# A change to a kernel

A Trainium2 kernel in Tile. Each change is traced through the code before it is run; then its result is given, and at the end why.

## The inputs

From the reference program:

~~~python
D_MODEL = 1024
BATCH = 1
SEQ = 512
DEPTH = 1
HEAD_DIM = 64
N_DIFF_HEADS = (D_MODEL // 2) // (2 * HEAD_DIM)
N_DIL_HEADS = (D_MODEL // 2) // HEAD_DIM
DIFF_WIDTH = N_DIFF_HEADS * 2 * HEAD_DIM
DIL_WIDTH = N_DIL_HEADS * HEAD_DIM
MIX_WIDTH = DIFF_WIDTH + DIL_WIDTH
D_FF = 256 * ((8 * D_MODEL // 3 + 255) // 256)
DILATED_CONFIGS = ((128, 1), (512, 4), (2048, 16))
NUM_BUCKETS = 32
MAX_DISTANCE = 2048
N_BIAS_COLS = 2 * N_DIFF_HEADS + N_DIL_HEADS
Q_BLOCK = 128
EPS = 1e-6
kernel_name = 'hybrid_diffattn_dilated_macaron'
_drawn_inputs = setup_inputs
def setup_inputs(seed: int = 0) -> dict:
    key = jax.random.key(seed)
    ks = jax.random.split(key, 20)
    f32 = jnp.float32
    nrm = lambda k, shape, scale: jax.random.normal(k, shape, f32) * scale
    gain = lambda k, shape: 1.0 + 0.05 * jax.random.normal(k, shape, f32)
    return {
        'x': jax.random.normal(ks[0], (BATCH, SEQ, D_MODEL), f32),
        'ffn1_norm': gain(ks[1], (DEPTH, D_MODEL)),
        'ffn1_w_gate': nrm(ks[2], (DEPTH, D_MODEL, D_FF), D_MODEL ** -0.5),
        'ffn1_w_up': nrm(ks[3], (DEPTH, D_MODEL, D_FF), D_MODEL ** -0.5),
        'ffn1_w_down': nrm(ks[4], (DEPTH, D_FF, D_MODEL), D_FF ** -0.5),
        'mix_norm': gain(ks[5], (DEPTH, D_MODEL)),
        'w_in': nrm(ks[6], (DEPTH, D_MODEL, 3 * MIX_WIDTH), D_MODEL ** -0.5),
        'lambda_q1': nrm(ks[7], (DEPTH, HEAD_DIM), 0.1),
        'lambda_k1': nrm(ks[8], (DEPTH, HEAD_DIM), 0.1),
        'lambda_q2': nrm(ks[9], (DEPTH, HEAD_DIM), 0.1),
        'lambda_k2': nrm(ks[10], (DEPTH, HEAD_DIM), 0.1),
        'subln_gain': gain(ks[11], (DEPTH, 2 * HEAD_DIM)),
        'w_out': nrm(ks[12], (DEPTH, MIX_WIDTH, D_MODEL), MIX_WIDTH ** -0.5),
        'ffn2_norm': gain(ks[13], (DEPTH, D_MODEL)),
        'ffn2_w_gate': nrm(ks[14], (DEPTH, D_MODEL, D_FF), D_MODEL ** -0.5),
        'ffn2_w_up': nrm(ks[15], (DEPTH, D_MODEL, D_FF), D_MODEL ** -0.5),
        'ffn2_w_down': nrm(ks[16], (DEPTH, D_FF, D_MODEL), D_FF ** -0.5),
        'rel_bias': nrm(ks[17], (NUM_BUCKETS, N_BIAS_COLS), 0.3),
        'final_norm': gain(ks[18], (D_MODEL,)),
    }
def setup_inputs(seed=0):
    import zlib
    import numpy as np
    out = dict(_drawn_inputs(seed))
    spreads = {}
    factors = {'lambda_k1': 25.056,
     'lambda_q2': 27.944,
     'lambda_k2': 42.028,
     'ffn2_norm': 3.125,
     'lambda_q1': 8.0,
     'mix_norm': 3.91}
    for name, (base, spread) in spreads.items():
        noise = np.random.default_rng([zlib.crc32(name.encode()), seed]).standard_normal(out[name].shape)
        drawn = base * np.exp(spread * noise) if base else spread * noise
        out[name] = __import__('jax').numpy.asarray(drawn.astype(out[name].dtype))
    for name, factor in factors.items():
        out[name] = (out[name] * factor).astype(out[name].dtype)
    return out
~~~

## The kernel

This version passes the check below. Parts that the changes do not touch are left out, as marked.

~~~python
# ... lines 1 to 3 stand in the diff
import concourse.bacc as _bacc
import concourse.bass as bass
import concourse.tile as _tile
from concourse import mybir
from concourse._compat import with_exitstack
from concourse.bass_utils import run_bass_kernel_spmd as _run
from concourse.masks import make_identity
F32 = mybir.dt.float32
F32R = mybir.dt.float32r
# ... lines 13 to 16 left out
P = 128
S = 512
D = 1024
FF = 2816
KD = D // P
JF = FF // P
HD = 64
NQ = S // P
EPS = 1e-6
LAM0 = 0.8 - 0.6 * math.exp(-0.3 * 0)
NB = 32
MAXD = 2048
RL = 640
BIG = 1.0e30
LAM_MAX = 1.0e30
WARM = 7
# ... lines 33 to 53 stand in the diff
    def slot(i, nm, dt=F32):
        return sl.tile([P, S], dt, tag=f"slot{i}", name=nm)
    def mm_bank(nm):
        return pp.tile([P, S], F32, tag="mm", name=nm, bufs=4)
    cp.tile([P, 96], F32, tag="pad", name="pad")
    xh = [cp.tile([P, S], F32R, tag=f"xh{k}", name=f"xh{k}") for k in range(KD)]
    xl = [cp.tile([P, S], F32R, tag=f"xl{k}", name=f"xl{k}") for k in range(KD)]
    sq = cp.tile([P, S], F32, tag="sq", name="sq")
    ones_m = cp.tile([P, P], F32, tag="ones", name="ones_m")
    ident = cp.tile([P, P], F32, tag="ident", name="ident")
    x = [None] + [cp.tile([P, S], F32, tag=f"x{k}", name=f"x{k}")[:] for k in range(1, KD)]
# ... lines 65 to 81 stand in the diff
        T.matmul(po, wh, mh, start=first, stop=False, skip_group_check=on)
        T.matmul(po, wh, ml, start=False, stop=False, skip_group_check=on)
        T.matmul(po, wl, mh, start=False, stop=last, skip_group_check=on)
    def gain(norm, k):
        return sm[:, norm * KD + k:norm * KD + k + 1]
    def split_x(k, norm, h, l, both=False):
        g = gain(norm, k)
        if both:
            A.activation(h[:, :256], x[k][:, :256], AF.Copy, scale=g)
            V.tensor_scalar_mul(h[:, 256:], x[k][:, 256:], g)
        else:
            A.activation(h[:], x[k], AF.Copy, scale=g)
        V.scalar_tensor_tensor(l[:], x[k], g, h[:].bitcast(F32), op0=ALU.mult, op1=ALU.subtract)
# ... lines 95 to 97 left out
    def square_x(k):
        if k == 0:
            A.activation(sq[:], x[k], AF.Square)
        else:
            t = tp.tile([P, S], F32, tag="ob", name=f"sqt{k}")
            A.activation(t[:], x[k], AF.Square)
            G.tensor_tensor(sq[:], sq[:], t[:], op=ALU.add)
# ... lines 105 to 121 left out
    def rstd(nm, res):
        def means():
            ps = pp.tile([P, S], F32, tag="s", name=f"st_{nm}", bufs=2)
            for i in range(NQ):
                T.matmul(ps[:, i:i + 1], sq[:, i * P:(i + 1) * P], ones_d[:, 0:1],
                         start=True, stop=True)
            v = sp.tile([P, NQ], F32, tag="nv", name=f"nv_{nm}")
            V.tensor_scalar_add(v[:], ps[:, :NQ], EPS)
            y = rsqrt_small(v[:], NQ, nm)
            col = res["col"] = sp.tile([P, NQ], F32, tag="rcol", name=f"rcol_{nm}")
            V.tensor_copy(col[:], y)
            dg = res["dg"] = tp.tile([P, S], F32, tag="ptb", name=f"dg_{nm}")
            for i in range(NQ):
                V.tensor_scalar_mul(dg[:, i * P:(i + 1) * P], ident[:], col[:, i:i + 1])
        def spread():
            pb = pp.tile([P, S], F32, tag="s", name=f"bc_{nm}", bufs=2)
            T.matmul(pb[:], ones_m[:], res["dg"][:], start=True, stop=True)
# ... lines 139 to 145 stand in the diff
        def activated(j, t):
            h = ah[j] = slot(j, f"ah{nm}{j}", F32R)
            l = al[j] = slot(JF + j, f"al{nm}{j}", F32R)
            A.copy(h[:], t[:])
            V.tensor_tensor(l[:], t[:], h[:].bitcast(F32), op=ALU.subtract)
        def gate(j, pg, pu):
            t1 = tp.tile([P, S], F32, tag="ptb", name=f"t1{nm}{j}")
            if j < n0:
                bc = res["bc"]
                V.tensor_tensor(t1[:], pg[:], bc[:], op=ALU.mult)
                A.activation(t1[:], t1[:], AF.Silu)
                t2 = tp.tile([P, S], F32, tag="ob", name=f"t2{nm}{j}")
# ... lines 158 to 163 left out
        def normed_x(p):
            for k in (2 * p, 2 * p + 1):
                n = slot(8 + k, f"nx{nm}{k}")
                nx.append(n)
                V.scalar_tensor_tensor(n[:], x[k], gain(norm, k), res["bc"][:],
                                       op0=ALU.mult, op1=ALU.mult)
# ... lines 170 to 176 stand in the diff
            tl.extend(t[:, :4 * HS] for t in rows)
            th.extend(more[:, 4 * p * HS:4 * (p + 1) * HS] for p in range(3))
            th.append([t[:, 4 * HS:] for t in rows])
        def normed_t(p):
            if p == 0:
# ... lines 182 to 191 stand in the diff
                    A.copy(th[p][:, c], t[:])
                    V.tensor_tensor(tl[p][:, c], t[:], th[p][:, c].bitcast(F32), op=ALU.subtract)
                else:
                    for q, u in enumerate((u0, u1)):
                        h = th[p][2 * i + q]
# ... lines 197 to 283 stand in the diff
            else:
                pg = mm_bank(f"pg{nm}{j}")
                pu = mm_bank(f"pu{nm}{j}")
            for hf in range(2):
                wh, wl = get_w(wgu[j, hf], f"gu{nm}{j}_{hf}")
                for kk in range(4):
                    k = hf * 4 + kk
                    for c, pt in ((0, pg), (1, pu)):
                        o = kk * 256 + c * P
                        mm3(pt[:], wh[:, o:o + P], wl[:, o:o + P], mv[0][k][:], mv[1][k][:],
                            k == 0, k == KD - 1)
                    if (j, k) in hooks:
# ... lines 296 to 326 stand in the diff
    one = sp.tile([P, 1], F32, tag="one", name="one", bufs=1)
    A.copy(one[:], ones_d[:])
    warm = pp.tile([P, S], F32, tag="s", name="warm", bufs=2)
    for i in range(WARM):
# ... lines 331 to 333 left out
    early = early_x("a")
    def add_square(k):
        V.tensor_tensor(sq[:], sq[:], sqts[k][:], op=ALU.add)
# ... lines 337 to 344 stand in the diff
                    nc.sync.dma_start(x0[:], xs)
                else:
                    nc.sync.dma_start(x[k], xT[(k - 1) * P:k * P, :])
# ... lines 348 to 360 left out
                for j in range(2):
                    for c in range(2):
                        o = kk * 512 + (2 * j + c) * P
                        mm3(heads[j][c][:], h[:, o:o + P], l[:, o:o + P],
                            early[0][k][:], early[1][k][:], k == 0, k == KD - 1)
        add_square(KD - 1)
# ... lines 367 to 379 stand in the diff
            T.matmul(pb[:16, :320], rb[:], oh[:, c0:c0 + 320], start=True, stop=True)
            V.tensor_tensor(bv[:, c0:c0 + 320], ac[:, c0:c0 + 320], pb[:16, :320],
                            op=ALU.subtract)
        nc.gpsimd.dma_start(dt_[:], bv)
# ... lines 384 to 386 left out
        nc.sync.dma_start(b[:], bass.AP(tensor=ap.tensor, offset=ap.offset,
                                        ap=[[1, P], [1, S]]))
        return b
# ... lines 390 to 399 stand in the diff
    V.tensor_tensor(lp, lt[:, 0:2, :], lt[:, 2:4, :], op=ALU.mult)
    ls = sp.tile([P, 2], F32, tag="lme", name="ls", bufs=1)
    V.reduce_sum(ls[:], lp, axis=AX.X)
# ... lines 403 to 423 left out
    at = {}
    def put(t, rank, f, *a):
        at.setdefault(t, []).append((rank, f, a))
    units, chunks = [], []
    held = {}
# ... lines 429 to 432 left out
    def load(n):
        if n < len(units) and n not in loaded:
            loaded[n] = load_w(*units[n])
            ready[n] = loaded[n][1:]
    def high(n, c):
        raw, h, l = loaded[n]
        A.copy(h[:, c:c + 512], raw[:, c:c + 512])
    def low(n, c):
        raw, h, l = loaded[n]
        V.tensor_tensor(l[:, c:c + 512], raw[:, c:c + 512], h[:, c:c + 512].bitcast(F32),
                        op=ALU.subtract)
    def prep(n, now=False):
# ... lines 445 to 460 left out
        st = {}
# ... lines 462 to 487 left out
        st = {}
# ... lines 489 to 548 left out
        st = {}
# ... lines 550 to 587 left out
            ptb = tp.tile([P, S], F32, tag="ptb", name=f"ptb{u}{m}{i}", bufs=2)
# ... lines 589 to 600 left out
            ob_ = tp.tile([P, S], F32, tag="ob", name=f"ob{u}")
# ... lines 602 to 614 left out
        def scale(a=0, b=NQ):
# ... lines 616 to 680 left out
        wh, wl = ready[wo_units[m]]
# ... lines 682 to 694 left out
    means, spread = rstd("n2", held)
# ... lines 696 to 702 left out
    with tc.manual_schedule(engines={mybir.EngineType.PE, mybir.EngineType.DVE,
                                     mybir.EngineType.Activation}):
# ... lines 705 to 728 left out
    early = early_x("b")
# ... lines 730 to 734 left out
    for m in range(WO, KD):
        if m > WO:
            prep(wo_units[m], True)
# ... lines 738 to 815 stand in the diff
    n = np.maximum(n, 0)
    ex = NB // 2
    nf = np.maximum(n, 1).astype(np.float32)
# ... lines 819 to 822 left out
def _shape_constants():
# ... lines 824 to 826 left out
    onehot = ((np.arange(NB)[:, None] == b[None, :]) & ok[None, :]).astype(np.float32)
    mult = ((d <= 128) * 1 + (d % 4 == 0) * 1 + (d % 16 == 0) * 1) * ok
    addc = np.zeros((16, RL), np.float32)
# ... lines 830 to 832 left out
def kernel(x, ffn1_norm, ffn1_w_gate, ffn1_w_up, ffn1_w_down, mix_norm, w_in,
# ... lines 834 to 836 left out
    def pair_tiles(l, r):
        n = l.shape[1] // P
        t = np.stack([a(l).reshape(2, 4, P, n, P), a(r).reshape(2, 4, P, n, P)], axis=0)
        return np.ascontiguousarray(t.transpose(4, 1, 3, 2, 0, 5)).reshape(n, 2, P, 1024)
    def col_tiles(w):
        k = w.shape[0] // P
# ... lines 843 to 852 stand in the diff
                              .transpose(0, 4, 1, 3, 2, 5)).reshape(4, 2, P, 1024)
    gcol = lambda g: a(g).reshape(KD, P).T
    smalls = np.concatenate([gcol(ffn1_norm), gcol(mix_norm), gcol(ffn2_norm), gcol(final_norm),
                             a(subln_gain).reshape(P, 1)], axis=1)
    lams = np.concatenate([a(lambda_q1), a(lambda_q2), a(lambda_k1), a(lambda_k2)], axis=1)
    xT = a(x[0]).T
    onehot, addc = _shape_constants()
    wgu1 = pair_tiles(a(ffn1_w_gate[0]), a(ffn1_w_up[0]))
    wf = wgu1[:2].reshape(2, 2, P, 2, 2, 256).transpose(1, 3, 2, 4, 0, 5).reshape(4, P, 1024)
    arrays = {
        "xs": np.ascontiguousarray(np.concatenate([xT[:P], smalls], axis=1)),
        "xT": np.ascontiguousarray(xT[P:]),
# ... lines 865 to 877 stand in the diff
        "addc": addc,
    }
    nc = _bacc.Bacc("TRN2", target_bir_lowering=False, num_devices=1,
                    dynamic_dma_scratch_size=4096)
    args = [nc.dram_tensor(n + "_dram", arrays[n].shape, mybir.dt.from_np(arrays[n].dtype),
                           kind="ExternalInput").ap() for n in _INS]
    args.append(nc.dram_tensor("out_0_dram", _OUT_SHAPE, F32, kind="ExternalOutput").ap())
# ... lines 885 to 888 left out
~~~

## The check

Each version is built for the chip and then run in the instruction-level simulator with its race detector on. The run must end, and the outputs must be finite and agree with the reference within bounds. A version can fail by a data race, a semaphore race, a deadlock, NaN or inf, wrong values, a read of memory that it has not written, or a refusal by the build. The simulator fills memory that was never written with NaN and refuses most reads of bytes that still belong to an earlier tile. Tile gives a tile its slot at its first write; tiles of one tag take their slots in the order in which the code first writes them, while other ready work may be reordered; a deadlock over slots is found when the kernel is built.

## Change 1, to the kernel above

~~~diff
--- before.py
+++ after.py
@@ -1,3 +1,4 @@
+import heapq
 import math
 from contextlib import ExitStack
 import numpy as np
@@ -33,21 +34,30 @@
 DIRECT = (0, 7)
 EARLY = (5, 3)
 PAIRED = (6, 4)
+PLAIN = 6
+SEVEN = (("a11", "w", "b11"), ("s3", "z", "t3"), ("s2", "x", "t2"), ("a12", "w", "b21"),
+         ("s1", "y", "t1"), ("a22", "x", "t4"), ("s4", "y", "b22"))
+LAST_SEVEN = SEVEN[:4] + (SEVEN[5], SEVEN[4], SEVEN[6])
+PAIR_SLOTS = ((6, 7, 16, 17, 18, 19, 20), (28, 29, 30, 31, 32, 33, 21),
+              (34, 35, 36, 37, 38, 39, 40), (41, 42, 12, 13, 43, 14, 15))
+GROUP_SUMS = (((8, 9), (10, 11), (8, 9), (10, 11)), ((8, 9), (10, 11), (0, 1), (2, 3)))
+STEP, PLAIN_STEP = 1410, 4080
 HS = S // 2
+ODD = 8
 F32_MAX = 3.4028234e38
 PSUM = bass.MemoryType.PSUM
 DRAM = bass.MemoryType.DRAM
 OFF = [0, 128, 384, 768]
 @with_exitstack
-def tile_macaron(ctx: ExitStack, tc, xs, xT, wf, wgu1, wst1, wd1, wqk, wv, wo, wgu2, wst2, wd2,
-                 lams, relb, onehot, addc, out):
+def tile_macaron(ctx: ExitStack, tc, xs, xT, wf, wgu1, wst1, wd1, wdg1, wqk, wv, wo, wgu2, wst2, wd2,
+                 wdg2, lams, relb, onehot, addc, out):
     nc = tc.nc
     V, A, G, T = nc.vector, nc.scalar, nc.gpsimd, nc.tensor
     ctx.enter_context(tc.manual_schedule(engines={mybir.EngineType.PE}))
     cp = ctx.enter_context(tc.tile_pool(name="cp", bufs=1))
     sl = ctx.enter_context(tc.tile_pool(name="sl", bufs=1))
+    tp = ctx.enter_context(tc.tile_pool(name="tp", bufs=2))
     wp = ctx.enter_context(tc.tile_pool(name="wp", bufs=3))
-    tp = ctx.enter_context(tc.tile_pool(name="tp", bufs=2))
     sp = ctx.enter_context(tc.tile_pool(name="sp", bufs=4))
     pp = ctx.enter_context(tc.tile_pool(name="pp", bufs=4, space=PSUM))
     dp = ctx.enter_context(tc.tile_pool(name="dp", bufs=1, space=DRAM))
@@ -65,17 +75,21 @@
     x0 = sp.tile([P, S + 4 * KD + 1], F32, tag="x0", name="x0", bufs=1)
     sm = x0[:, S:]
     x[0] = x0[:, :S]
-    def load_w(src, nm, n=1024):
+    w_all = wp.tile([P, 6 * 1024 + ODD], F32R, tag="w", name="w", bufs=1)
+    w_used = [0]
+    def w_place(shift=0):
+        o = w_used[0] % 3 * 1024 + shift
+        w_used[0] += 1
+        return w_all[:, o:o + 1024], w_all[:, 3072 + o:4096 + o]
+    def load_w(src, nm, n=1024, shift=0):
         raw = wp.tile([P, 1024], F32, tag="raw", name=f"raw_{nm}")
         nc.sync.dma_start(raw[:, :n], src)
-        h = wp.tile([P, 1024], F32R, tag="wh", name=f"wh_{nm}")
-        l = wp.tile([P, 1024], F32R, tag="wl", name=f"wl_{nm}")
-        return raw, h, l
+        return (raw, *w_place(shift))
     def split_w(raw, h, l, a, b):
         A.copy(h[:, a:b], raw[:, a:b])
         V.tensor_tensor(l[:, a:b], raw[:, a:b], h[:, a:b].bitcast(F32), op=ALU.subtract)
-    def get_w(src, nm, n=1024):
-        raw, h, l = load_w(src, nm, n)
+    def get_w(src, nm, n=1024, shift=0):
+        raw, h, l = load_w(src, nm, n, shift)
         split_w(raw, h, l, 0, n)
         return h, l
     def mm3(po, wh, wl, mh, ml, first, last, on=False):
@@ -139,7 +153,8 @@
             bc = res["bc"] = cp.tile([P, S], F32, tag="rbc", name=f"rbc_{nm}")
             V.tensor_copy(bc[:], pb[:])
         return means, spread
-    def ffn(wgu, wst, wd, n0, n1, norm, early, res, nm, hooks, first=None, last_halves=None):
+    def ffn(wgu, wst, wd, wdg, n0, n1, norm, early, res, nm, hooks, ended, first=None,
+            bias=None, last=None):
         eh, el = early
         ah, al, due = [None] * JF, [None] * JF, []
         nx, th, tl = [], [], []
@@ -170,7 +185,6 @@
                 A.copy(xh[k][:], n[:])
                 V.tensor_tensor(xl[k][:], n[:], xh[k][:].bitcast(F32), op=ALU.subtract)
         def t_places():
-            tp.tile([P, 8], F32, tag="odd", name=f"odd{nm}", bufs=1)
             rows = [tp.tile([P, 5 * HS], F32R, tag=f"pr{p % 2}", name=f"tt{nm}{p}")
                     for p in range(4)]
             more = tp.tile([P, 12 * HS], F32R, tag="tx", name=f"tx{nm}", bufs=1)
@@ -182,10 +196,12 @@
                 t_places()
             t0, t1 = nx[2 * p], nx[2 * p + 1]
             u0, u1 = slice(0, HS), slice(HS, S)
-            V.tensor_tensor(t0[:, u0], t0[:, u1], t0[:, u0], op=ALU.subtract)
+            V.tensor_tensor(t0[:, u0], t0[:, u0], t0[:, u1], op=ALU.subtract)
             V.tensor_tensor(t0[:, u1], t1[:, u1], t0[:, u1], op=ALU.subtract)
-            V.tensor_tensor(t1[:, u1], t1[:, u1], t0[:, u0], op=ALU.subtract)
-            V.tensor_tensor(t1[:, u0], t1[:, u0], t1[:, u1], op=ALU.subtract)
+            V.scalar_tensor_tensor(t1[:, u1], t1[:, u1], -1.0, t0[:, u0],
+                                   op0=ALU.mult, op1=ALU.subtract)
+            V.scalar_tensor_tensor(t1[:, u0], t1[:, u1], -1.0, t1[:, u0],
+                                   op0=ALU.mult, op1=ALU.subtract)
             for i, t in enumerate((t0, t1)):
                 c = slice(i * S, (i + 1) * S)
                 if p < 3:
@@ -197,87 +213,314 @@
                         A.copy(h, t[:, u])
                         V.tensor_tensor(tl[p][:, i * S + q * HS:i * S + (q + 1) * HS], t[:, u],
                                         h.bitcast(F32), op=ALU.subtract)
-        def block(k, half):
-            c = slice(half * HS, (half + 1) * HS)
-            return xh[k][:, c], xl[k][:, c]
-        def pair(j):
-            src = [wst[j + i - n1] for i in range(2)]
-            ups = [up(j + i, src[i][1]) for i in range(2)] if j == n1 else []
-            (r0, h0, l0), (r1, h1, l1) = [load_w(src[i][0], f"sg{nm}{j + i}") for i in range(2)]
-            u0, u1 = slice(0, 512), slice(512, 1024)
-            h2, l2, h3, l3 = [wp.tile([P, 1024], F32R, tag=t, name=f"{t}_{i}{nm}{j}")
-                              for i in (2, 3) for t in ("wh", "wl")]
-            s1 = tp.tile([P, S], F32, tag="ob", name=f"s1{nm}{j}")
-            s2 = tp.tile([P, S], F32, tag="ob", name=f"s2{nm}{j}")
-            def split(t, h, l):
-                A.copy(h, t)
-                V.tensor_tensor(l, t, h.bitcast(F32), op=ALU.subtract)
-                return h, l
-            a11 = split(r0[:, u0], h0[:, u0], l0[:, u0])
-            V.tensor_tensor(s1[:], r1[:, u0], r1[:, u1], op=ALU.add)
-            V.tensor_tensor(s2[:], s1[:], r0[:, u0], op=ALU.subtract)
-            w2 = split(s2[:], h0[:, u1], l0[:, u1])
-            w1 = split(s1[:], h1[:, u0], l1[:, u0])
-            V.tensor_tensor(r1[:, u0], r0[:, u0], r1[:, u0], op=ALU.subtract)
-            w3 = split(r1[:, u0], h1[:, u1], l1[:, u1])
-            a12 = split(r0[:, u1], h2[:, u0], l2[:, u0])
-            V.tensor_tensor(s2[:], r0[:, u1], s2[:], op=ALU.subtract)
-            a22 = split(r1[:, u1], h2[:, u1], l2[:, u1])
-            w4 = split(s2[:], h3[:, u0], l3[:, u0])
-            pa, pb, pc, pd = [mm_bank(f"p{c}{nm}{j}")[:, :HS] for c in "wxyz"]
-            def product(po, w, mv, first, last):
-                for p in range(4):
-                    o = slice(p * P, (p + 1) * P)
-                    mm3(po, w[0][:, o], w[1][:, o], *mv(p), first and p == 0, last and p == 3, not first)
-            def b(i, half):
-                return lambda p: block(2 * p + i, half)
-            def t(i):
-                c = slice(i * HS, (i + 1) * HS)
-                return lambda p: (th[p][i] if p == 3 else th[p][:, c], tl[p][:, c])
-            g0 = tp.tile([P, S], F32, tag="ptb", name=f"g0{nm}{j}")
-            g1 = tp.tile([P, S], F32, tag="ptb", name=f"g1{nm}{j}")
-            w = sq[:, :HS] if (j // 2) % 2 else sq[:, HS:]
-            left, right = slice(0, HS), slice(HS, S)
-            product(pa, a11, b(0, 0), True, True)
-            A.copy(w, pa)
-            product(pb, w2, t(3), True, True)
-            V.tensor_tensor(w, pb, w, op=ALU.add)
-            product(pc, w1, t(0), True, True)
-            product(pd, w3, t(1), True, True)
-            V.tensor_tensor(g1[:, right], pd, w, op=ALU.add)
-            V.tensor_tensor(g1[:, right], pc, g1[:, right], op=ALU.add)
-            product(pa, a12, b(1, 0), False, True)
-            A.activation(g0[:, left], pa, AF.Silu)
-            product(pd, a22, t(2), False, True)
-            V.tensor_tensor(g1[:, left], pd, w, op=ALU.add)
-            A.activation(g1[:], g1[:], AF.Silu)
-            product(pc, w4, b(1, 1), False, True)
-            V.tensor_tensor(g0[:, right], pc, w, op=ALU.add)
-            A.activation(g0[:, right], g0[:, right], AF.Silu)
-            for i, g in enumerate((g0, g1)):
-                pu = ups[i] if ups else up(j + i, src[i][1])
-                V.tensor_tensor(g[:], pu[:], g[:], op=ALU.mult)
-                activated(j + i, g)
-        def up(j, src):
-            wh, wl = get_w(src, f"su{nm}{j}")
-            pu = pp.tile([P, S], F32, tag="t", name=f"pu{nm}{j}", bufs=2)
+        def up(j):
+            wh, wl = up_w[j]
+            pu = ups[j] = pp.tile([P, S], F32, tag="t", name=f"pu{nm}{j}", bufs=2)
             for k in range(KD):
-                o = slice(k * P, (k + 1) * P)
+                o = k // 2 * P + k % 2 * 4 * P
+                o = slice(o, o + P)
                 mm3(pu[:], wh[:, o], wl[:, o], xh[k][:], xl[k][:], k == 0, k == KD - 1)
-                prepared(j, k)
-            return pu
+                yield k
+        def up_weights(j):
+            up_w[j] = get_w(wst[j - n1][1], f"su{nm}{j}")
+        ups, up_w = {}, {}
+        left, right = slice(0, HS), slice(HS, S)
+        units = [("g", n1)]
+        for j in range(n1 + 2, PLAIN + 8, 2):
+            units += [("g", j), ("u", j)]
+        units += [("p", m) for m in range(5)] + [("d", 0, m) for m in range(0, KD, 2)]
+        for j in range(PLAIN + 8, JF, 2):
+            units += [("g", j), ("u", j)]
+        units += [("p", m) for m in range(5, KD)] + [("d", 1, m) for m in range(0, KD, 2)]
+        ops, begin, starts, now = [], {}, [], 0
+        for u in units:
+            begin[u] = len(ops)
+            seven = LAST_SEVEN if last is not None and u == units[-1] else SEVEN
+            for o in (("p",),) if u[0] == "p" else seven:
+                ops.append((u, o))
+                starts.append(now)
+                now += PLAIN_STEP if u[0] == "p" else STEP
+        starts.append(now)
+        def rows(u):
+            if u[0] == "d":
+                return wdg[u[1], u[2]], wdg[u[1], u[2] + 1]
+            return [wst[u[1] + i - n1][int(u[0] == "u")] for i in range(2)]
+        def sum_slots(u):
+            if u[0] == "d":
+                return GROUP_SUMS[u[1]][u[2] // 2]
+            if u == units[0]:
+                return PAIR_SLOTS[0][:2]
+            if u[1] == PLAIN + 8:
+                return GROUP_SUMS[0][u[0] == "u"]
+            o = 2 if u[0] == "g" else 4
+            return PAIR_SLOTS[(u[1] - PLAIN) // 2 % 4][o:o + 2]
+        sums, raws, second, made, half, g, hs = {}, {}, {}, {}, [], {}, {}
+        def weight_sums(u):
+            r0, r1 = rows(u)
+            a11, a21, a22 = r0[:, :512], r1[:, :512], r1[:, 512:]
+            sums[u] = []
+            for i, (a, b) in enumerate(((a21, a22), (a11, a21))):
+                t = slot(sum_slots(u)[i], f"s{2 * i + 1}{nm}{'_'.join(map(str, u))}")
+                nc.sync.dma_start(t[:], a)
+                nc.gpsimd.dma_start(t[:], b, accum_op=ALU.add)
+                sums[u].append(t)
+        def load(u):
+            raws[u] = []
+            whole = [wd[u[1]]] if u[0] == "p" else [rows(u)[0], rows(u)[1][:, 512:]]
+            for a in whole:
+                t = wp.tile([P, 1024], F32, tag="raw", name=f"raw{len(raws[u])}{nm}{u[0]}")
+                nc.sync.dma_start(t[:, :a.shape[-1]], a)
+                raws[u].append(t)
+        def source(t):
+            u, o = ops[t]
+            r0 = raws[u][0]
+            if o[0] == "p":
+                return r0[:, :PLAIN * P]
+            return {"a11": r0[:, :512], "a12": r0[:, 512:], "a22": raws[u][-1][:, :512],
+                    "s1": sums[u][0][:], "s3": sums[u][1][:], "s2": second.get(u),
+                    "s4": second.get(u)}[o[0]]
+        def total(t):
+            u, o = ops[t]
+            r0 = raws[u][0]
+            if o[0] == "s2":
+                s2 = second[u] = tp.tile([P, S], F32, tag="ob", name=f"s2{nm}{t}")[:]
+                V.tensor_tensor(s2, sums[u][0][:], r0[:, :512], op=ALU.add)
+            else:
+                V.tensor_tensor(second[u], r0[:, 512:], second[u], op=ALU.add)
+        def high(t):
+            u, o = ops[t]
+            if o[0] == "p":
+                half.clear()
+                h, l = w_place()
+                made[t] = h[:, :PLAIN * P], l[:, :PLAIN * P]
+            else:
+                if not half:
+                    h, l = w_place(ODD)
+                    half.extend([(h[:, :512], l[:, :512]), (h[:, 512:], l[:, 512:])])
+                    if t and ops[t - 1][1][0] == "p":
+                        half.pop(0)
+                made[t] = half.pop(0)
+            A.copy(made[t][0], source(t))
+        def low(t):
+            h, l = made[t]
+            V.tensor_tensor(l, source(t), h.bitcast(F32), op=ALU.subtract)
+        def moving(u, block):
+            if u[0] == "d":
+                return [hs[PLAIN + 8 * u[1] + 2 * p][block] for p in range(4)]
+            if block[0] == "b":
+                k, c = int(block[1]) - 1, (left, right)[int(block[2]) - 1]
+                return [(xh[2 * p + k][:, c], xl[2 * p + k][:, c]) for p in range(4)]
+            i = ("t1", "t3", "t4", "t2").index(block)
+            c = slice(i * HS, (i + 1) * HS)
+            return [(th[p][i] if p == 3 else th[p][:, c], tl[p][:, c]) for p in range(4)]
+        events, count = [], [0]
+        def at(time, rank, f, *a):
+            count[0] += 1
+            heapq.heappush(events, (time, rank, count[0], f, a))
+        def put(time, f, *a):
+            at(time, 0, f, *a)
+        def run(until):
+            while events and events[0][0] <= until:
+                _, _, _, f, a = heapq.heappop(events)
+                f(*a)
+        def add(o, a, b):
+            V.tensor_tensor(o, a, b, op=ALU.add)
+        def mul(o, a, b):
+            V.tensor_tensor(o, a, b, op=ALU.mult)
+        def less(o, a, b):
+            V.tensor_tensor(o, a, b, op=ALU.subtract)
+        def stt(o, a, f, b, op1):
+            V.scalar_tensor_tensor(o, a, f, b, op0=ALU.mult, op1=op1)
+        def product(t):
+            u, o = ops[t]
+            h, l = made.pop(t)
+            if o[0] == "p":
+                m = u[1]
+                po = mm_bank(f"pd{nm}{m}")
+                for k in range(PLAIN):
+                    c = slice(k * P, (k + 1) * P)
+                    mm3(po[:], h[:, c], l[:, c], ah[k][:], al[k][:], k == 0, k == PLAIN - 1)
+                put(starts[t + 1], stt, x[m], po[:], 0.5, x[m], ALU.add)
+                return
+            if t == begin[u]:
+                made[u] = {}
+                for b, tag in zip("wxyz", bank_tags(u)):
+                    made[u][b] = pp.tile([P, S], F32, tag=tag, name=f"p{b}{u[0]}{nm}{t}",
+                                         bufs=4 if tag == "mm" else 2)[:, :HS]
+            banks = made[u]
+            seeded = o[0] not in ("a11", "s3")
+            for p, mv in enumerate(moving(u, o[2])):
+                c = slice(p * P, (p + 1) * P)
+                mm3(banks[o[1]], h[:, c], l[:, c], *mv, not seeded and p == 0, p == 3, seeded)
+            if o[0] == "a11":
+                put(starts[t + 1], A.copy, banks["x"], banks["w"])
+            elif o[0] == "s2":
+                put(starts[t + 1], A.copy, banks["y"], banks["x"])
+            elif u[0] == "d":
+                down_step(starts[t + 1], u, o[0], banks)
+            else:
+                pair_step(starts[t + 1], u, o[0], banks)
+        def bank_tags(u):
+            seq = [v for v in units if v[0] != "p"]
+            n = seq.index(u)
+            return ("mm",) * 4 if n == 0 or n % 2 else ("s", "t", "t", "s")
+        def pair_step(t, u, o, banks):
+            j = u[1]
+            pw, px, py, pz = (banks[b] for b in "wxyz")
+            p7 = (sq if u[0] == "u" else res["bc"])[:, left]
+            if o == "s3":
+                put(t, A.copy, p7, pz)
+            elif u[0] == "g":
+                if o == "a12":
+                    g[j] = [tp.tile([P, S], F32, tag="ptb", name=f"g{r}{nm}{j}") for r in range(2)]
+                    put(t, A.activation, g[j][0][:, left], pw, AF.Silu)
+                g0, g1 = g[j]
+                if o == "s1":
+                    put(t, add, g1[:, right], py, p7)
+                elif o == "a22":
+                    put(t, add, g1[:, left], px, p7)
+                    put(t + STEP, lambda: A.activation(g1[:], g1[:], AF.Silu, scale=-1.0))
+                elif o == "s4":
+                    put(t, A.activation, g0[:, right], py, AF.Silu)
+                    if j == n1:
+                        for r in (1, 0):
+                            put(t + (2 - r) * STEP, mul, g[j][r][:], ups[j + r][:], g[j][r][:])
+                        kept(j, t + STEP, t + 2 * STEP, t + 2 * STEP)
+            else:
+                g0, g1 = g[j]
+                if o == "a12":
+                    put(t, mul, g0[:, left], pw, g0[:, left])
+                elif o == "s1":
+                    put(t, add, sq[:, right], py, p7)
+                elif o == "a22":
+                    put(t, add, sq[:, left], px, p7)
+                    put(t, stt, g1[:], sq[:], -1.0, g1[:], ALU.mult)
+                elif o == "s4":
+                    put(t, mul, g0[:, right], py, g0[:, right])
+                    kept(j, t - STEP, t - 3 * STEP, t)
+        def kept(j, t1, t0, t2):
+            g0, g1 = g[j]
+            def cast(o, a):
+                A.copy(o, a)
+            def rest(o, a, h):
+                V.tensor_tensor(o, a, h.bitcast(F32), op=ALU.subtract)
+            def parts(t, h, l, a):
+                put(t, cast, h, a)
+                put(t + STEP, rest, l, a, h)
+            if j < PLAIN:
+                for r, t in ((1, t1), (0, t2)):
+                    h = ah[j + r] = slot(j + r, f"ah{nm}{j + r}", F32R)
+                    l = al[j + r] = slot(JF + j + r, f"al{nm}{j + r}", F32R)
+                    parts(t + STEP, h[:], l[:], g[j][r][:])
+                return
+            places = [lambda n=n, i=i: slot(i, f"h{n}{nm}{j}", F32R)
+                      for n, i in enumerate(PAIR_SLOTS[(j - PLAIN) // 2 % 4])]
+            t = {}
+            def b11():
+                t["b"] = places[0]()
+                A.copy(t["b"][:, left], g0[:, left])
+            def b2():
+                t["h2"] = places[1]()
+                A.copy(t["h2"][:], g1[:])
+            def b2_rest():
+                t["l2"] = places[2]()
+                rest(t["l2"][:], g1[:], t["h2"][:])
+            def t0_parts():
+                t["h0"] = places[3]()
+                A.copy(t["h0"][:], g0[:])
+            def t0_rest():
+                t["l0"] = places[4]()
+                rest(t["l0"][:], g0[:], t["h0"][:])
+            def t1_parts():
+                t["h1"] = places[5]()
+                A.copy(t["h1"][:], g1[:])
+            def t1_rest():
+                t["l1"] = places[6]()
+                rest(t["l1"][:], g1[:], t["h1"][:])
+                b = hs[j] = {"b11": (t["b"][:, left], t["b"][:, right])}
+                for n, i, c in (("b21", 2, left), ("b22", 2, right), ("t1", 0, left),
+                                ("t3", 0, right), ("t4", 1, left), ("t2", 1, right)):
+                    b[n] = t[f"h{i}"][:, c], t[f"l{i}"][:, c]
+            put(t0 + STEP, b11)
+            put(t0 + 2 * STEP, lambda: rest(t["b"][:, right], g0[:, left], t["b"][:, left]))
+            put(t1 + STEP, b2)
+            n = max(t1, t2) + STEP
+            put(n, b2_rest)
+            put(n, less, g0[:, left], g0[:, left], g0[:, right])
+            put(n, less, g0[:, right], g1[:, right], g0[:, right])
+            put(n + STEP, t0_parts)
+            put(n + STEP, stt, g1[:, right], g1[:, right], -1.0, g0[:, left], ALU.subtract)
+            put(n + STEP, stt, g1[:, left], g1[:, right], -1.0, g1[:, left], ALU.subtract)
+            put(n + 2 * STEP, t0_rest)
+            put(n + 2 * STEP, t1_parts)
+            put(n + 3 * STEP, t1_rest)
+        def down_step(t, u, o, banks):
+            _, group, m = u
+            pw, px, py, pz = (banks[b] for b in "wxyz")
+            p7 = res["bc"][:, left]
+            x0_, x1_ = x[m], x[m + 1]
+            if o == "s3":
+                put(t, A.copy, p7, pz)
+                for c in (left, right):
+                    put(t + STEP, stt, x1_[:, c], p7, -0.5, x1_[:, c], ALU.add)
+            elif o == "a12":
+                put(t, stt, x0_[:, left], pw, 0.5, x0_[:, left], ALU.add)
+            elif o == "s1":
+                put(t, stt, x1_[:, right], py, -0.5, x1_[:, right], ALU.add)
+            elif o == "a22":
+                put(t, stt, x1_[:, left], px, -0.5, x1_[:, left], ALU.add)
+            else:
+                put(t, stt, x0_[:, right], py, 0.5, x0_[:, right], ALU.add)
+            if last is not None and u == units[-1]:
+                last(t, o, put)
+            elif group == 1 and o in ("a22", "s4"):
+                ended(m + (o == "a22"), t, put)
+        def pipeline():
+            seen = {}
+            for t, (u, o) in enumerate(ops):
+                if o[0] == "p":
+                    at(starts[t] - 2 * PLAIN_STEP, 1, load, u)
+                    at(starts[t] - 2 * STEP, 3, high, t)
+                    at(starts[t] - STEP, 2.5, low, t)
+                else:
+                    if t == begin[u]:
+                        if u != units[0]:
+                            time, s0 = starts[t] - 14 * STEP, sum_slots(u)
+                            if s0 in seen:
+                                time = max(time, starts[begin[seen[s0]] + 2])
+                            seen[s0] = u
+                            at(time, 1, weight_sums, u)
+                        at(starts[t] - 7 * STEP, 1.5, load, u)
+                    if o[0] in ("s2", "s4"):
+                        at(starts[t] - 5 * STEP, 2, total, t)
+                    at(starts[t] - 4 * STEP, 3, high, t)
+                    at(starts[t] - 3 * STEP, 2.5, low, t)
+                at(starts[t], 4, product, t)
+            if bias is not None:
+                at(starts[begin["p", 5]], 5, bias[0])
+                at(starts[begin["d", 1, 0] + 2], 5, bias[1])
+            up_weights(n1 + 1)
+            for i in range(2):
+                for k in up(n1 + i):
+                    prepared(n1 + i, k)
+                    run((8 * i + k - 15) * 680)
+            run(1 << 40)
         j0 = 0
         if first is not None:
             j0 = 2
             due += first
         prepare = {(n0 - 2 + p // 2, 1 + p % 2 * 4): (normed_x, p) for p in range(4)}
         prepare.update({(n0, 3): (normed_t, 0), (n0, 7): (normed_t, 1),
-                        (n0 + 1, 3): (normed_t, 2), (n0 + 2, 3): (normed_t, 3)})
+                        (n0 + 1, 3): (normed_t, 2), (n0 + 2, 0): (normed_t, 3)})
         def prepared(j, k):
             if (j, k) in prepare:
                 f, p = prepare[j, k]
                 f(p)
+        order = ExitStack()
         for j in range(j0, n1):
+            if j == n0:
+                order.enter_context(tc.manual_schedule(engines={mybir.EngineType.SP,
+                                                                mybir.EngineType.Pool}))
             mv = (eh, el) if j < n0 else (xh, xl)
             if j == 2 and first is not None:
                 pg, pu = [pp.tile([P, S], F32, tag="t", name=f"p{c}{nm}2", bufs=2) for c in "gu"]
@@ -296,31 +539,16 @@
                         hooks[j, k]()
                         while due and "bc" in res:
                             gate(*due.pop(0))
+                    if (j, k) == (n1 - 1, 5):
+                        up_weights(n1)
                     prepared(j, k)
+                    if (j, k) == (n0, 0):
+                        weight_sums(units[0])
             due.append((j, pg, pu))
             while due and "bc" in res:
                 gate(*due.pop(0))
-        for j in range(n1, JF, 2):
-            pair(j)
-        for m in range(KD):
-            if m == 1 and "down" in hooks:
-                hooks["down"]()
-            if m == KD - 1 and last_halves is not None:
-                parts = [get_w(wd[m, :, c0 * P:min(JF, c0 + 8) * P], f"d{nm}{m}_{c0}",
-                               min(8, JF - c0) * P) for c0 in range(0, JF, 8)]
-                last_halves(parts, ah, al)
-                break
-            po = mm_bank(f"pd{nm}{m}")
-            for c0 in range(0, JF, 8):
-                n = min(8, JF - c0)
-                wh, wl = get_w(wd[m, :, c0 * P:(c0 + n) * P], f"d{nm}{m}_{c0}", n * P)
-                for kk in range(n):
-                    k = c0 + kk
-                    o = kk * P
-                    mm3(po[:], wh[:, o:o + P], wl[:, o:o + P], ah[k][:], al[k][:],
-                        k == 0, k == JF - 1)
-            V.scalar_tensor_tensor(x[m], po[:], 0.5, x[m], op0=ALU.mult, op1=ALU.add)
-            yield m
+        with order, tc.manual_schedule(engines={mybir.EngineType.DVE, mybir.EngineType.Activation}):
+            pipeline()
     G.memset(ones_m[:], 1.0)
     ones_d = sp.tile([P, 1], F32, tag="onesd", name="ones_d", bufs=1)
     G.memset(ones_d[:], 1.0 / D)
@@ -337,8 +565,7 @@
     with tc.manual_schedule(engines={mybir.EngineType.DVE, mybir.EngineType.Activation}):
         for t in range(4):
             raw = wp.tile([P, 1024], F32, tag="raw", name=f"raw_f{t}")
-            h = wp.tile([P, 1024], F32R, tag="wh", name=f"wh_f{t}")
-            l = wp.tile([P, 1024], F32R, tag="wl", name=f"wl_f{t}")
+            h, l = w_place()
             for kk in range(2):
                 k = 2 * t + kk
                 if k == 0:
@@ -367,13 +594,17 @@
     firsts = [(j, *heads[j]) for j in range(2)]
     make_identity(nc, ident)
     dt_ = dp.tile([16, RL], F32, name="bias_rows")
-    def bias_rows():
+    bias_in = []
+    def bias_load():
         oh = tp.tile([P, 1280], F32, tag="pr0", name="oh")[:NB, :RL]
         nc.gpsimd.dma_start(oh, onehot)
         rb = sp.tile([NB, 16], F32, tag="rb", name="rb", bufs=1)
         nc.gpsimd.dma_start(rb[:], relb)
         ac = tp.tile([P, 1280], F32, tag="pr1", name="ac")[:16, :RL]
         nc.gpsimd.dma_start(ac, addc)
+        bias_in.extend([oh, rb, ac])
+    def bias_rows():
+        oh, rb, ac = bias_in
         bv = tp.tile([P, 1280], F32, tag="pr0", name="bv")[:16, :RL]
         for c0 in (0, 320):
             pb = pp.tile([P, S], F32, tag="s", name=f"pbias{c0}", bufs=2)
@@ -390,10 +621,24 @@
     n1 = {}
     means, spread = rstd("n1", n1)
     means()
-    for m in ffn(wgu1, wst1, wd1, EARLY[0], PAIRED[0], 0, early, n1, "a",
-                 {(2, 2): spread, "down": bias_rows}, firsts):
-        split_x(m, 1, xh[m], xl[m])
-        square_x(m)
+    def squared(m, t, put):
+        if m == 0:
+            put(t + STEP, A.activation, sq[:], x[m], AF.Square)
+            return
+        sqt = {}
+        def square():
+            sqt[0] = tp.tile([P, S], F32, tag="ptb", name=f"sqd{m}")
+            A.activation(sqt[0][:], x[m], AF.Square)
+        put(t + STEP, square)
+        put(t + 2 * STEP, lambda: V.tensor_tensor(sq[:], sq[:], sqt[0][:], op=ALU.add))
+    def to_mixer(m, t, put):
+        g = gain(1, m)
+        put(t + STEP, lambda: A.activation(xh[m][:], x[m], AF.Copy, scale=g))
+        squared(m, t, put)
+        put(t + 2 * STEP, lambda: V.scalar_tensor_tensor(xl[m][:], x[m], g, xh[m][:].bitcast(F32),
+                                                  op0=ALU.mult, op1=ALU.subtract))
+    ffn(wgu1, wst1, wd1, wdg1, EARLY[0], PAIRED[0], 0, early, n1, "a", {(2, 2): spread}, to_mixer,
+        firsts, (bias_load, bias_rows))
     lt = tp.tile([P, S], F32, tag="ob", name="lt")[:, :4 * HD].rearrange("p (a d) -> p a d", a=4)
     nc.gpsimd.dma_start(lt.rearrange("p a d -> p (a d)"), lams.to_broadcast([P, 4 * HD]))
     lp = tp.tile([P, S], F32, tag="ob", name="lp")[:, :2 * HD].rearrange("p (a d) -> p a d", a=2)
@@ -738,78 +983,72 @@
         wo_ps[m] = mm_bank(f"pwo{m}")
         wo_mm(m, range(KD))
         wo_end(m)
-    m7 = KD - 1
     eps = sp.tile([P, 1], F32, tag="eps", name="eps", bufs=1)
     G.memset(eps[:], EPS)
-    def last_halves(parts, ah, al):
-        st = {}
-        def products(hh, ks):
-            if ks[0] == 0:
-                st["po", hh] = mm_bank(f"pdl{hh}")
-            c = slice(hh * HS, (hh + 1) * HS)
-            for k in ks:
-                wh, wl = parts[k // 8]
-                o = (k % 8) * P
-                mm3(st["po", hh][:, :HS], wh[:, o:o + P], wl[:, o:o + P], ah[k][:, c], al[k][:, c],
-                    k == 0, k == JF - 1)
-        def update(hh):
-            c = slice(hh * HS, (hh + 1) * HS)
-            V.scalar_tensor_tensor(x[m7][:, c], st["po", hh][:, :HS], 0.5, x[m7][:, c],
-                                   op0=ALU.mult, op1=ALU.add)
-            t = st["sq", hh] = tp.tile([P, S], F32, tag="ob", name=f"sql{hh}")
-            A.activation(t[:, :HS], x[m7][:, c], AF.Square)
-        def means(hh):
-            ps = pp.tile([P, S], F32, tag="s", name=f"st_n4{hh}", bufs=2)
-            n = NQ // 2
-            for i in range(n):
-                c = slice((hh * n + i) * P, (hh * n + i + 1) * P)
-                T.matmul(ps[:, i:i + 1], sq[:, c], ones_d[:, 0:1], start=True, stop=False)
-                T.matmul(ps[:, i:i + 1], st["sq", hh][:, i * P:(i + 1) * P], ones_d[:, 0:1],
-                         start=False, stop=True)
-            y = sp.tile([P, n], F32, tag="ly", name=f"ly{hh}")
-            t = sp.tile([P, n], F32, tag="lt", name=f"lt{hh}")
-            A.activation(y[:], ps[:, :n], AF.Sqrt, bias=eps[:])
-            V.reciprocal(y[:], y[:])
-            V.scalar_tensor_tensor(t[:], y[:], -0.5, y[:], op0=ALU.mult, op1=ALU.mult)
-            V.scalar_tensor_tensor(t[:], ps[:, :n], EPS, t[:], op0=ALU.add, op1=ALU.mult)
-            V.scalar_tensor_tensor(y[:], t[:], 1.5, y[:], op0=ALU.add, op1=ALU.mult)
-            dg = st["dg", hh] = tp.tile([P, S], F32, tag="ptb", name=f"dgl{hh}")
-            for i in range(n):
-                V.tensor_scalar_mul(dg[:, i * P:(i + 1) * P], ident[:], y[:, i:i + 1])
-        def spread(hh):
-            pb = pp.tile([P, S], F32, tag="t", name=f"bcl{hh}", bufs=2)
-            T.matmul(pb[:, :HS], ones_m[:], st["dg", hh][:, :HS], start=True, stop=True)
-            c = slice(hh * HS, (hh + 1) * HS)
-            for g2 in range(KD // 2):
-                y = cp.tile([P, S], F32, tag=f"xh{hh * 4 + g2}", name=f"y{hh}{g2}")
-                y2 = y[:].rearrange("p (m q) -> p m q", m=2)
-                for j in range(2):
-                    m = 2 * g2 + j
-                    V.scalar_tensor_tensor(y2[:, j, :], x[m][:, c], sm[:, 3 * KD + m:3 * KD + m + 1],
-                                           pb[:, :HS], op0=ALU.mult, op1=ALU.mult)
-                    if hh == 1 and g2 == KD // 2 - 1:
-                        nc.sync.dma_start(out[m * P:(m + 1) * P, c], y2[:, j, :])
-                if hh == 0 or g2 < KD // 2 - 1:
-                    nc.sync.dma_start(
-                        out[2 * g2 * P:(2 * g2 + 2) * P, c].rearrange("(m p) q -> p m q", p=P), y2)
-        root = sp.tile([P, 1], F32, tag="root", name="root", bufs=1)
-        A.activation(root[:], sq[:, :1], AF.Sqrt)
-        products(0, range(JF))
-        update(0)
-        products(1, range(0, 5))
-        means(0)
-        products(1, range(5, 11))
-        spread(0)
-        products(1, range(11, JF))
-        update(1)
-        means(1)
-        spread(1)
+    root = sp.tile([P, 1], F32, tag="root", name="root", bufs=1)
+    fin = {}
+    def last(t, o, put):
+        left, right = slice(0, HS), slice(HS, S)
+        if o == "s3":
+            fin["sq"] = [slot(4 + i, f"sql{i}") for i in range(2)]
+        q6, q7 = fin["sq"]
+        for name, n, q, c in (("a12", KD - 2, q6, left), ("a22", KD - 1, q7, left),
+                              ("s1", KD - 1, q7, right), ("s4", KD - 2, q6, right)):
+            if o == name:
+                put(t, A.activation, q[:, c], x[n][:, c], AF.Square)
+        if o == "s3":
+            put(t, A.activation, root[:], eps[:], AF.Sqrt)
+        elif o == "s1":
+            put(t, final_means, 0)
+        elif o == "s4":
+            put(t, final_end)
+    def final_means(hh):
+        ps = pp.tile([P, S], F32, tag="mm", name=f"st_n4{hh}", bufs=4)
+        n = NQ // 2
+        for i in range(n):
+            c = slice((hh * n + i) * P, (hh * n + i + 1) * P)
+            for q, src in enumerate((sq, *fin["sq"])):
+                T.matmul(ps[:, i:i + 1], src[:, c], ones_d[:, 0:1], start=q == 0, stop=q == 2)
+        y = sp.tile([P, n], F32, tag="ly", name=f"ly{hh}")
+        t = sp.tile([P, n], F32, tag="lt", name=f"lt{hh}")
+        A.activation(y[:], ps[:, :n], AF.Sqrt, bias=eps[:])
+        V.reciprocal(y[:], y[:])
+        V.scalar_tensor_tensor(t[:], y[:], -0.5, y[:], op0=ALU.mult, op1=ALU.mult)
+        V.scalar_tensor_tensor(t[:], ps[:, :n], EPS, t[:], op0=ALU.add, op1=ALU.mult)
+        V.scalar_tensor_tensor(y[:], t[:], 1.5, y[:], op0=ALU.add, op1=ALU.mult)
+        dg = fin["dg", hh] = tp.tile([P, S], F32, tag="ptb", name=f"dgl{hh}")
+        for i in range(n):
+            V.tensor_scalar_mul(dg[:, i * P:(i + 1) * P], ident[:], y[:, i:i + 1])
+    def final_spread(hh):
+        pb = fin["pb", hh] = pp.tile([P, S], F32, tag="mm", name=f"bcl{hh}", bufs=4)
+        T.matmul(pb[:, :HS], ones_m[:], fin["dg", hh][:, :HS], start=True, stop=True)
+    def final_out(hh, pairs):
+        c = slice(hh * HS, (hh + 1) * HS)
+        pb = fin["pb", hh]
+        for g2 in pairs:
+            y = cp.tile([P, S], F32, tag=f"xh{hh * 4 + g2}", name=f"y{hh}{g2}")
+            y2 = y[:].rearrange("p (m q) -> p m q", m=2)
+            for j in range(2):
+                m = 2 * g2 + j
+                V.scalar_tensor_tensor(y2[:, j, :], x[m][:, c], sm[:, 3 * KD + m:3 * KD + m + 1],
+                                       pb[:, :HS], op0=ALU.mult, op1=ALU.mult)
+                if hh == 1 and g2 == KD // 2 - 1:
+                    nc.sync.dma_start(out[m * P:(m + 1) * P, c], y2[:, j, :])
+            if hh == 0 or g2 < KD // 2 - 1:
+                nc.sync.dma_start(
+                    out[2 * g2 * P:(2 * g2 + 2) * P, c].rearrange("(m p) q -> p m q", p=P), y2)
+    def final_end():
+        final_spread(0)
+        final_out(0, range(1))
+        final_means(1)
+        final_out(0, range(1, 4))
+        final_spread(1)
+        final_out(1, range(4))
     n3 = {}
     means, spread = rstd("n3", n3)
-    for m in ffn(wgu2, wst2, wd2, EARLY[1], PAIRED[1], 2, early, n3, "b",
-                 {(0, 4): means, (0, 7): spread}, last_halves=last_halves):
-        square_x(m)
-_INS = ["xs", "xT", "wf", "wgu1", "wst1", "wd1", "wqk", "wv", "wo", "wgu2", "wst2", "wd2",
+    ffn(wgu2, wst2, wd2, wdg2, EARLY[1], PAIRED[1], 2, early, n3, "b",
+        {(0, 4): means, (0, 7): spread}, squared, last=last)
+_INS = ["xs", "xT", "wf", "wgu1", "wst1", "wd1", "wdg1", "wqk", "wv", "wo", "wgu2", "wst2", "wd2", "wdg2",
         "lams", "relb", "onehot", "addc"]
 _OUT_SHAPE = [D, S]
 def _bucket(n):
@@ -843,10 +1082,14 @@
         n = w.shape[1] // P
         return np.ascontiguousarray(a(w).reshape(k, P, n, P).transpose(2, 1, 0, 3)).reshape(n, P, k * P)
     def block_tiles(g, u, n):
-        g, u = [col_tiles(t)[n:].reshape(JF - n, P, KD, P) for t in (g, u)]
-        g = np.concatenate([g[:, :, 0::2], g[:, :, 1::2]], axis=2)
-        return np.ascontiguousarray(np.stack([g, u], axis=1)).reshape(JF - n, 2, P, KD * P)
+        t = np.stack([col_tiles(w)[n:].reshape(JF - n, P, KD, P) for w in (g, u)], axis=1)
+        t = np.concatenate([t[:, :, :, 0::2], t[:, :, :, 1::2]], axis=3)
+        return np.ascontiguousarray(t).reshape(JF - n, 2, P, KD * P)
+    def group_tiles(w):
+        t = w[:, :, PLAIN * P:].reshape(KD, P, 2, 4, 2, P)
+        return np.ascontiguousarray(t.transpose(2, 0, 1, 4, 3, 5)).reshape(2, KD, P, 8 * P)
     wi = a(w_in[0])
+    wd1, wd2 = col_tiles(a(ffn1_w_down[0])), col_tiles(a(ffn2_w_down[0]))
     qa, ka, va, qb, kb, vb = [wi[:, i * 512:(i + 1) * 512] for i in range(6)]
     wqk = pair_tiles(np.concatenate([qa, qb], 1), np.concatenate([ka, kb], 1))
     wv = np.ascontiguousarray(np.stack([va, vb]).reshape(2, 2, 4, P, 2, 256)
@@ -865,13 +1108,15 @@
         "wf": np.ascontiguousarray(wf),
         "wgu1": np.ascontiguousarray(wgu1[:PAIRED[0]]),
         "wst1": block_tiles(ffn1_w_gate[0], ffn1_w_up[0], PAIRED[0]),
-        "wd1": col_tiles(a(ffn1_w_down[0])),
+        "wd1": np.ascontiguousarray(wd1[:, :, :PLAIN * P]),
+        "wdg1": group_tiles(wd1),
         "wqk": wqk,
         "wv": wv,
         "wo": col_tiles(a(w_out[0])),
         "wgu2": np.ascontiguousarray(pair_tiles(a(ffn2_w_gate[0]), a(ffn2_w_up[0]))[:PAIRED[1]]),
         "wst2": block_tiles(ffn2_w_gate[0], ffn2_w_up[0], PAIRED[1]),
-        "wd2": col_tiles(a(ffn2_w_down[0])),
+        "wd2": np.ascontiguousarray(wd2[:, :, :PLAIN * P]),
+        "wdg2": group_tiles(wd2),
         "lams": np.ascontiguousarray(lams),
         "relb": a(rel_bias),
         "onehot": onehot,
~~~

### Trace

1. The hunks, in order.
 - Constants: the seven-product tables, `PAIR_SLOTS`, `GROUP_SUMS`, `STEP` 1410, `PLAIN_STEP` 4080, `ODD` 8. `tp` is now created before `wp`.
 - `w_all` (6152 columns) replaces tags `wh` and `wl`. `w_place` walks three places of 1024 columns for high parts, and three for low parts at +3072.
 - `normed_t`: signs changed. `t_places`: the `odd` pad goes.
 - `ffn`: `pair`, the old `up` and the down loop become an event heap that emits products, sums, casts and updates under manual order. DMA adds into slots are issued from Pool.
 - The loop over j adds `up_weights`, `weight_sums(units[0])`, and manual SP and Pool order from `n0`.
 - `bias_load` is split from `bias_rows`; `squared` and `to_mixer` are new; the last block becomes `last` and `final_*`.
 - Host: `block_tiles`, `group_tiles`, plain `wd` cut to 768 columns.

2. Algebra. `normed_t` and `kept` give t1 = b11-b12, t3 = b22-b12, t2 = -(b11+b22-b12), t4 = b11+b22-b12-b21. Weight sums are s1 = a21+a22, s3 = a11+a21, s2 = s1+a11, s4 = a12+s2. This is the Winograd form with the second block row negated: w = P1+P2, x = P1+s2·t2, y = x+s1·t1. Then x+a22·t4+p7 and y+p7 are the negated second row, and `scale=-1.0`, `-1.0` and `-0.5` undo the sign. The formulas agree.

3. PSUM seeds. `A.copy(banks["x"], banks["w"])` is followed by matmuls with start False. The Trainium skill says that a ScalarE write leaves the written-bits alone, so they must already be set on columns 0:256. Unit 0 uses four `mm` banks, last written by `pg`/`pu` over 512 columns. Even later units put x and y in `t`, which `up` wrote over 512 columns. Later x and y banks follow w, x, y, z or `pd` tiles, all covering 0:256. The seeds are added to.

4. Weight places. Does `ODD` let a second half spill 8 columns into a live neighbour? Stage "a" has 7 seven-product units before the first plain one: 49 operations, so the last occupies a first half and `half.clear()` drops the second. After the fifth plain product, `half.pop(0)` starts in a second half, whose spill meets a plain place already consumed. At the start, `high(1)` at -4230 spills into the weights of `up(n1)`, all of whose matmuls are emitted by then. `high(3)` at -1410 spills into columns 0:8 of `up(n1+1)`, read only at k = 0, at -4760. No live bytes are lost.

5. Slots. Sums for g16 take 30 and 31, held by `hs[8]`, at the start of g14, when every group-0 down product has been emitted. Sums (0,1) and (2,3) come after the last plain product. `raw` loads can block SP, for example the second load of unit 1 at time 0, until `total` at +1 STEP; that total needs no later SP transfer. These waits end.

6. Tag `ptb` has two buffers (`tp`, `bufs=2`) and holds `g0`, `g1` of each pair. Is a pair done with them before the next pair first writes its own? Take an ordinary pair whose u unit ends at T. `kept(j, t - STEP, t - 3 * STEP, t)` gives n = T+1 STEP, so `t1_rest` comes at T+4. The next g unit starts at T; its first write of `g1`, `put(t, add, g1[:, right], py, p7)` after s1 (fifth operation), comes at T+5. `t1_rest` is ahead by one step.

7. The first pair of stage "a" differs. There n1 = 6 = `PLAIN`, so `if j < PLAIN` is false and the full `places` path runs. The call is `kept(j, t + STEP, t + 2 * STEP, t + 2 * STEP)` with T = starts[7], so n = T+3. Then:
 - T+4: `t0_parts` on ACT;
 - T+5: `t0_rest` on DVE and `t1_parts` on ACT;
 - T+6: `t1_rest` on DVE, reading `g1[:]` of pair 6.
 `units` goes from ("g", 6) straight to ("g", 8), which starts at T. Its a12 write of the new `g0` is at T+4 on ACT, after `t0_parts` (same time, earlier count). It waits for `t0_rest` on DVE at T+5, which can run.
 Its s1 write of the new `g1` is on DVE at T+5. Both `ptb` buffers are taken: one by the new `g0`, the other by pair 6's `g1`, whose last reader `t1_rest` is emitted at T+6.

8. Could DVE run `t1_rest` first? `pipeline()` is entered under `tc.manual_schedule(engines={mybir.EngineType.DVE, mybir.EngineType.Activation})`, so DVE takes its instructions in emission order. The add waits for a slot that only a later instruction of the same queue frees: a cycle on one engine, whatever the timing. No other `ptb` tile appears here that would shift the slots, and `g` is requested from `tp` without a larger `bufs`.

9. Stage "b": n1 = 4 < `PLAIN`, so `parts` ends at T+4 and there is no such cycle.

10. `squared`. In a group-1 unit a22 precedes s4, so `ended(m+1)` comes before `ended(m)`. For m = 0, x[1] is posted with t = starts[6]: its add into `sq` is at starts[6]+2820. x[0] is posted with t = starts[7]: `A.activation(sq[:], x[0], AF.Square)` is at starts[7]+1410, the same number. Both have rank 0, and the add has the lower count, so it pops first and the square of x[0] then overwrites `sq`. The sum loses x[1] squared, about one eighth of the mean: finite and wrong, if the kernel were ever run.

11. Remaining places. The last unit is index 22 ("a") or 24 ("b"), both even, on `s`/`t`, so `final_means` finds `mm` banks free. `bias_rows` takes `s` while unit 19 uses `mm`. New PSUM operands are fp32 with one PSUM tensor per VectorE instruction, and Pool touches none. `w_all` replaces about the same bytes as the removed tags.

12. Ranking. Step 7's cycle is met first, since slot deadlocks are found when the kernel is built; step 10's wrong sum needs a run. Step 7 rests on manual order being emission order, which the heap's design assumes. If the builder could lift `t1_rest` over the add, wrong values would follow. The forecast is a deadlock over the `ptb` slots.

Verdict before the run: it deadlocks (chance of passing: 6 in 100).

### Result

The version deadlocked.

~~~text
DeadlockException: Deadlock detected!
Tile raw1ag_1080 (needed by I-1081, InstDMACopy from kernel.py::272) is waiting for a slot of tag 'raw' of pool 'wp' (bufs=3); all of that tag's slots are held by raw0ag_1078, raw0au_932, raw1au_934.
Tile g1a8_1011 (needed by I-1038, InstTensorTensor from kernel.py::327) is waiting for a slot of tag 'ptb' of pool 'tp' (bufs=2); all of that tag's slots are held by g0a8_1010, g1a6_876.
If the tiles on a line above must be live at the same time, raise bufs= for their tag or give some of them another tag.
  line 1130, in kernel: with _tile.TileContext(nc) as tc:
~~~

## Trying a fix

Step 7 found it: `g1a8_1011` lacks a `ptb` slot while `g0a8_1010` and `g1a6_876` hold both, because `t1_rest` comes one `STEP` late. The `raw` line follows, since DVE no longer frees raws. Step 10's overwrite of `sq` by x[0]'s square is mended too.

~~~diff
--- before.py
+++ after.py
@@ -385,6 +385,6 @@
                     if j == n1:
                         for r in (1, 0):
-                            put(t + (2 - r) * STEP, mul, g[j][r][:], ups[j + r][:], g[j][r][:])
-                        kept(j, t + STEP, t + 2 * STEP, t + 2 * STEP)
+                            put(t + (1 - r) * STEP, mul, g[j][r][:], ups[j + r][:], g[j][r][:])
+                        kept(j, t, t + STEP, t + STEP)
             else:
                 g0, g1 = g[j]
@@ -623,5 +623,5 @@
     means()
     def squared(m, t, put):
-        if m == 0:
+        if m == 1:
             put(t + STEP, A.activation, sq[:], x[m], AF.Square)
             return
~~~

The first pair's `t1_rest` moves to T+5, where its earlier count puts it ahead of the add that writes the new `g1`. The multiply of `g1` at T still follows its Silu, whose count is earlier. With `m == 1` the first square precedes every add into `sq`. No tile or byte is added. The same-time order is exact in integers but tight, and a later slot or value fault that the early deadlock hid remains the main risk. Chance of passing: 77 in 100.

The patched version gave wrong values.

~~~text
output 0 (1, 512, 1024): relative error 3.451e-01 (under 2e-2 is asked for); farthest at (0, 301, 338): 0.40862783789634705 for -2.2413852214813232
~~~

### A second try, on top of the first

The run shows that the deadlock is gone; wrong values that it hid now show. They come from the first pair of stage "a", in `kept(j, t, t + STEP, t + STEP)`. With T = starts[7], `b11` copies `g0[:, left]` at T+2 and its low part, `rest(t["b"][:, right], g0[:, left], t["b"][:, left])`, is emitted at T+3. But n = max(T, T+1)+1 = T+2, where `less` already turns `g0[:, left]` into b11-b12. The low part becomes minus b12 plus the rounding rest, so every down product with b11 is wrong. Change 1 had the same slip: `less` at T+3, `rest` at T+4. Ordinary pairs pass t0 three steps lower and read in time. A repair must emit `rest` before `less`; passing t as t0 does this and leaves n unchanged, so the `ptb` cure stays.

~~~diff
--- before.py
+++ after.py
@@ -386,5 +386,5 @@
                         for r in (1, 0):
                             put(t + (1 - r) * STEP, mul, g[j][r][:], ups[j + r][:], g[j][r][:])
-                        kept(j, t, t + STEP, t + STEP)
+                        kept(j, t, t, t + STEP)
             else:
                 g0, g1 = g[j]
~~~

Now `b11` comes at T+1, behind the multiply of `g0` at T+1, which has the lower count; its `rest` comes at T+2, again ahead of `less` by count. The times are integer sums, so the ties are exact. Stage "b" does not use t0. Slot 6 is asked for one step earlier, long after the sums of unit 0 are read. A further wrong value elsewhere in the large change is the remaining risk. Chance of passing: 88 in 100.

The patched version passed the check.

The last run confirms the three mends together: no deadlock, right values; the patched version was not run on a chip. They cure the faults for the check and give up one step of spacing in a first pair. The `m == 1` hunk was never tested alone. Three sentences of the second try's text need correction: after the first try only group 0's b11 products of stage "a" were wrong, `t - 3 * STEP` is four steps below the first try's t0, and stage "b" does use t0, from j = 6 on; only its first pair, whose call was changed, ignores it.

## Why change 1 failed

Two rules decide the case. Under `manual_schedule` an engine keeps emission order, so when a new tile's first write on that engine must wait for an old tile's slot, every read of the old tile on the same engine has to be emitted before that write. A read on another engine may be emitted later, as `t0_rest` is in step 7, provided that it does not itself wait for anything behind the blocked write. Before change 1, `pair` emitted `activated` for both tiles before the next pair, and the feed-forward stage held only PE in manual order.

The second fault is one of values. Tile takes dependencies from the order in which the code emits the instructions, here the order of the heap. A `rest` emitted after an in-place `less` on its source reads the new data, correctly synchronised and wrong, so no race is reported. High and low part have to be taken from the same contents. Before the change `activated` emitted both at once and nothing overwrote the tile.

A third rule covers `sq`: the instruction that starts a sum has to be emitted before every add. The old down loop gave rows in rising m, so m = 0 came first; the new units end row m+1 before row m.

On a chip. The build stops while the instructions are being ordered, so no program exists and nothing reaches a chip.

The trace in hindsight. The forecast of a deadlock over `ptb` was right. Steps 7 and 8 decided it and recount correctly; step 6's ordinary pair, T+4 against T+5, also holds.

Step 5 is false in "These waits end": its example, unit 1 at time 0, does end, but a later `raw` load waits for ever behind the blocked DVE queue.

Step 7 lists the first pair's instructions from T+4 on and passes over b11. With its own n = T+3, `less` overwrites `g0[:, left]` one step before b11's `rest` reads it. Step 2's formulas agree, but they say nothing of when each source is read. The first try kept that one-step gap, and its run gave a relative error of 3.451e-01.

Step 12's doubt whether the builder could lift `t1_rest` over the add is settled: it does not. Its ranking also leaves out b11 among the wrong values that wait behind the deadlock.

Step 10's fault recounts: with `starts` counted from the first product of unit ("d", 1, 0), both instructions fall at starts[7]+1410 and the add pops first. No run shows it alone, since the first try already mended it. The patched version starts the sum at `m == 1`, the row that ends first.

To carry over. When a hand-timed schedule fixes an engine's order, recompute the first unit, whose timing differs from the steady state, for two things: whether the reads that free a tag's old tile can run without anything queued behind the new tile's first write, and whether every read that needs a tile's old contents is emitted before the in-place update of them.
